# A change to a kernel

A Trainium2 kernel in Tile. Each change is traced through the code before it is run; then its result is given, and at the end why.

## The reference

~~~python
import numpy as np
def setup_inputs():
    return {
        "x": np.random.randn(8192, 8192).astype(np.float32),
    }
def reference(x: np.ndarray) -> np.ndarray:
    return np.linalg.norm(x, ord=np.inf, axis=1)
import numpy as _np_drawn
_drawn = setup_inputs
def setup_inputs():
    _np_drawn.random.seed(28297910)
    return _drawn()
~~~

## The kernel

This version passes the check below.

~~~python
from contextlib import ExitStack
import concourse.bass as bass
import concourse.tile as tile
from concourse import mybir
from concourse.masks import make_identity
from concourse._compat import with_exitstack
P = 128
FP32 = mybir.dt.float32
MAX = mybir.AluOpType.max
HEAD = 4
PAIRS = 28
PIECES = (
    [[8192]] * HEAD
    + [[16384]] * 23
    + [[8192, 8192], [7232, 9152], [6720, 9664], [8640, 7744], [5568, 5568, 5248]]
    + [[4480, 3712], [3392, 1920, 2880], [2752, 1600, 2048, 1792]]
    + [[1792, 1664, 1472, 1280, 1088, 896]]
)
RING = 3 * 16384
CUT = 48
K = 4
@with_exitstack
def kernel_body(
    ctx: ExitStack,
    tc: tile.TileContext,
    x: bass.AP,
    out: bass.AP,
):
    nc = tc.nc
    n_rows, n_cols = x.shape
    R = n_rows // P
    assert R == 64 and n_cols == 8192
    X_ONE = 2 * PAIRS
    single = ctx.enter_context(tc.tile_pool(name="single", bufs=1))
    psum_pool = ctx.enter_context(tc.tile_pool(name="psum", bufs=1, space=bass.MemoryType.PSUM))
    ring = single.tile([P, RING], FP32)
    res = single.tile([P, R - 1], FP32)
    part = single.tile([P, R - 1 - CUT, K], FP32)
    nc.gpsimd.memset(part, 0.0)
    ident = single.tile([P, P], FP32)
    make_identity(nc, ident)
    n_last = len(PIECES[-1]) - 1
    w_last = PIECES[-1][-1]
    last = single.tile([P, w_last + n_last], FP32)
    fin = single.tile([P, 1], FP32)
    def absmax(dst, src):
        nc.vector.tensor_reduce(
            out=dst, in_=src, axis=mybir.AxisListType.X, op=MAX, apply_absolute_value=True,
        )
    def singles_out():
        n = R - 1 - X_ONE
        ps = psum_pool.tile([n, P], FP32, name="ps_singles")
        sb = single.tile([n, P], FP32, name="sb_singles")
        nc.tensor.transpose(ps, res[:, X_ONE:], ident)
        nc.scalar.copy(sb, ps)
        nc.scalar.dma_start(
            out=out[X_ONE * P : (R - 1) * P].rearrange("(r p) -> r p", p=P), in_=sb
        )
    def pairs_out():
        sb = single.tile([PAIRS, P, 2], FP32, name="sb_pairs")
        both = res[:, :X_ONE].rearrange("p (g r) -> p g r", r=2)
        for r in range(2):
            ps = psum_pool.tile([PAIRS, P], FP32, name=f"ps_pairs{r}")
            nc.tensor.transpose(ps, both[:, :, r], ident)
            nc.scalar.copy(sb[:, :, r], ps)
        nc.scalar.dma_start(
            out=out[: X_ONE * P].rearrange("(g p r) -> g p r", p=P, r=2), in_=sb
        )
    at = 0
    next_pair, next_one = 0, X_ONE
    for u, widths in enumerate(PIECES):
        k = sum(widths) // n_cols
        if k == 2:
            row, next_pair = next_pair, next_pair + 2
        else:
            row, next_one = next_one, next_one + 1
        src = x[row * P : (row + k) * P].rearrange("(p r) m -> p (r m)", r=k)
        off = 0
        n_part = {}
        for h, w in enumerate(widths):
            final = u == len(PIECES) - 1 and h == n_last
            if final:
                buf = last[:, :w]
            else:
                if at + w > RING:
                    at = 0
                buf = ring[:, at : at + w]
                at += w
            nc.sync.dma_start(out=buf, in_=src[:, off : off + w])
            if final:
                absmax(fin[:, :1], last)
                break
            s = 0
            while s < w:
                r = row + (off + s) // n_cols
                left = n_cols - (off + s) % n_cols
                c = (w - s) // n_cols if left == n_cols else 0
                if c and r + c <= CUT:
                    absmax(
                        res[:, r : r + c],
                        buf[:, s : s + c * n_cols].rearrange("p (c m) -> p c m", m=n_cols),
                    )
                    s += c * n_cols
                    continue
                e = min(w, s + left)
                i = n_part.get(r, 0)
                n_part[r] = i + 1
                if r == R - 1:
                    absmax(last[:, w_last + i : w_last + i + 1], buf[:, s:e])
                else:
                    absmax(part[:, r - CUT, i : i + 1], buf[:, s:e])
                s = e
            off += w
        if u == len(PIECES) - 2:
            nc.vector.tensor_reduce(
                out=res[:, CUT:], in_=part, axis=mybir.AxisListType.X, op=MAX,
            )
            pairs_out()
            singles_out()
    fin_ps = psum_pool.tile([1, P], FP32)
    fin_sb = single.tile([1, P], FP32)
    nc.tensor.transpose(fin_ps, fin, ident)
    nc.vector.tensor_copy(out=fin_sb, in_=fin_ps)
    nc.sync.dma_start(out=out[(R - 1) * P :].rearrange("(r p) -> r p", p=P), in_=fin_sb)
_INS = ['x']
_OUTS = [((8192,), 'float32')]
def kernel(**inputs):
    import numpy as _np
    import concourse.bacc as _bacc
    import concourse.tile as _tile
    from concourse import mybir as _mybir
    from concourse.bass_utils import run_bass_kernel_spmd as _run
    nc = _bacc.Bacc("TRN2", target_bir_lowering=False, num_devices=1)
    arrays, args = {}, []
    for name in _INS:
        a = _np.ascontiguousarray(inputs[name])
        if a.dtype.kind in "iu":
            a = a.astype(_np.int64)
        arrays[f"in_{name}_dram"] = a
        args.append(nc.dram_tensor(f"in_{name}_dram", a.shape, _mybir.dt.from_np(a.dtype), kind="ExternalInput").ap())
    for i, (shape, dtype) in enumerate(_OUTS):
        dt = _mybir.dt.from_np(_np.dtype(dtype))
        args.append(nc.dram_tensor(f"out_{i}_dram", shape, dt, kind="ExternalOutput").ap())
    with _tile.TileContext(nc) as tc:
        kernel_body(tc, *args)
    r = _run(nc, [arrays], core_ids=[0])
    got = tuple(r.results[0][f"out_{i}_dram"] for i in range(len(_OUTS)))
    return got[0]
~~~

## The check

Each version is built for the chip and then run in the instruction-level simulator with its race detector on. The run must end, and the outputs must be finite and agree with the reference within bounds. A version can fail by a data race, a semaphore race, a deadlock, NaN or inf, wrong values, a read of memory that it has not written, or a refusal by the build. The simulator fills memory that was never written with NaN and refuses most reads of bytes that still belong to an earlier tile. Tile gives a tile its slot at its first write; tiles of one tag take their slots in the order in which the code first writes them, while other ready work may be reordered; a deadlock over slots is found when the kernel is built.

## Change 1, to the kernel above

~~~diff
--- before.py
+++ after.py
@@ -2,7 +2,6 @@
 import concourse.bass as bass
 import concourse.tile as tile
 from concourse import mybir
-from concourse.masks import make_identity
 from concourse._compat import with_exitstack
 P = 128
 FP32 = mybir.dt.float32
@@ -19,6 +18,7 @@
 RING = 3 * 16384
 CUT = 48
 K = 4
+LANES = 24
 @with_exitstack
 def kernel_body(
     ctx: ExitStack,
@@ -31,64 +31,90 @@
     R = n_rows // P
     assert R == 64 and n_cols == 8192
     X_ONE = 2 * PAIRS
+    n_ones = R - 1 - X_ONE
     single = ctx.enter_context(tc.tile_pool(name="single", bufs=1))
     psum_pool = ctx.enter_context(tc.tile_pool(name="psum", bufs=1, space=bass.MemoryType.PSUM))
     ring = single.tile([P, RING], FP32)
     res = single.tile([P, R - 1], FP32)
     part = single.tile([P, R - 1 - CUT, K], FP32)
-    nc.gpsimd.memset(part, 0.0)
     ident = single.tile([P, P], FP32)
-    make_identity(nc, ident)
     n_last = len(PIECES[-1]) - 1
     w_last = PIECES[-1][-1]
     last = single.tile([P, w_last + n_last], FP32)
     fin = single.tile([P, 1], FP32)
-    def absmax(dst, src):
-        nc.vector.tensor_reduce(
-            out=dst, in_=src, axis=mybir.AxisListType.X, op=MAX, apply_absolute_value=True,
-        )
-    def singles_out():
-        n = R - 1 - X_ONE
-        ps = psum_pool.tile([n, P], FP32, name="ps_singles")
-        sb = single.tile([n, P], FP32, name="sb_singles")
-        nc.tensor.transpose(ps, res[:, X_ONE:], ident)
-        nc.scalar.copy(sb, ps)
-        nc.scalar.dma_start(
-            out=out[X_ONE * P : (R - 1) * P].rearrange("(r p) -> r p", p=P), in_=sb
-        )
-    def pairs_out():
-        sb = single.tile([PAIRS, P, 2], FP32, name="sb_pairs")
-        both = res[:, :X_ONE].rearrange("p (g r) -> p g r", r=2)
-        for r in range(2):
-            ps = psum_pool.tile([PAIRS, P], FP32, name=f"ps_pairs{r}")
-            nc.tensor.transpose(ps, both[:, :, r], ident)
-            nc.scalar.copy(sb[:, :, r], ps)
-        nc.scalar.dma_start(
-            out=out[: X_ONE * P].rearrange("(g p r) -> g p r", p=P, r=2), in_=sb
-        )
+    fin_sb = single.tile([1, P], FP32)
+    sb_ones = single.tile([n_ones, P], FP32)
+    sb_pairs = single.tile([PAIRS, P, 2], FP32)
+    ps_ones = psum_pool.tile([n_ones, P], FP32)
+    ps_pairs = [psum_pool.tile([PAIRS, P], FP32, name=f"ps_pairs{r}") for r in range(2)]
+    fin_ps = psum_pool.tile([1, P], FP32)
+    landed = [tc.alloc_semaphore(f"landed{i}") for i in range(LANES)]
+    reduced = tc.alloc_semaphore("reduced")
+    ready = tc.alloc_semaphore("ready")
+    turned = tc.alloc_semaphore("turned")
+    copied = tc.alloc_semaphore("copied")
+    stored = tc.alloc_semaphore("stored")
+    loads = []
     at = 0
     next_pair, next_one = 0, X_ONE
-    for u, widths in enumerate(PIECES):
+    for widths in PIECES:
         k = sum(widths) // n_cols
         if k == 2:
             row, next_pair = next_pair, next_pair + 2
         else:
             row, next_one = next_one, next_one + 1
-        src = x[row * P : (row + k) * P].rearrange("(p r) m -> p (r m)", r=k)
         off = 0
+        for w in widths:
+            if at + w > RING:
+                at = 0
+            loads.append((row, off, w, k, at))
+            at += w
+            off += w
+    n_loads = len(loads)
+    joined_before = n_loads - len(PIECES[-1])
+    with tc.tile_critical():
+        nc.gpsimd.memset(part, 0.0).then_inc(ready)
+        nc.gpsimd.memset(ident, 0.0).then_inc(ready)
+        nc.gpsimd.affine_select(
+            out=ident, in_=ident, compare_op=mybir.AluOpType.not_equal, fill=1.0, base=0,
+            pattern=[[-1, P]], channel_multiplier=1,
+        )._wait_ge(ready, 2).then_inc(ready)
+        count = 0
+        done_at = []
+        def dve(ins):
+            nonlocal count
+            count += 1
+            return ins.then_inc(reduced)
+        def absmax(dst, src):
+            return dve(nc.vector.tensor_reduce(
+                out=dst, in_=src, axis=mybir.AxisListType.X, op=MAX, apply_absolute_value=True,
+            ))
         n_part = {}
-        for h, w in enumerate(widths):
-            final = u == len(PIECES) - 1 and h == n_last
+        nc.vector.wait_ge(ready, 1)
+        for i, (row, off, w, k, at) in enumerate(loads):
+            final = i == n_loads - 1
+            buf = last[:, :w] if final else ring[:, at : at + w]
+            src = x[row * P : (row + k) * P].rearrange("(p r) m -> p (r m)", r=k)
+            load = nc.sync.dma_start(out=buf, in_=src[:, off : off + w])
+            load.then_inc(landed[i % LANES], 16)
+            if not final:
+                over = [
+                    j for j in range(i)
+                    if loads[j][4] < at + w and at < loads[j][4] + loads[j][2]
+                ]
+                if over:
+                    load._wait_ge(reduced, done_at[over[-1]])
+            def first(ins):
+                ins._wait_ge(landed[i % LANES], 16 * (i // LANES + 1))
+            if i == joined_before:
+                nc.vector.wait_ge(reduced, count)
+                dve(nc.vector.tensor_reduce(
+                    out=res[:, CUT:], in_=part, axis=mybir.AxisListType.X, op=MAX,
+                ))
+                joined = count
             if final:
-                buf = last[:, :w]
-            else:
-                if at + w > RING:
-                    at = 0
-                buf = ring[:, at : at + w]
-                at += w
-            nc.sync.dma_start(out=buf, in_=src[:, off : off + w])
-            if final:
-                absmax(fin[:, :1], last)
+                nc.vector.wait_ge(reduced, count)
+                first(absmax(fin[:, :1], last))
                 break
             s = 0
             while s < w:
@@ -96,32 +122,43 @@
                 left = n_cols - (off + s) % n_cols
                 c = (w - s) // n_cols if left == n_cols else 0
                 if c and r + c <= CUT:
-                    absmax(
+                    e = s + c * n_cols
+                    red = absmax(
                         res[:, r : r + c],
-                        buf[:, s : s + c * n_cols].rearrange("p (c m) -> p c m", m=n_cols),
+                        buf[:, s:e].rearrange("p (c m) -> p c m", m=n_cols),
                     )
-                    s += c * n_cols
-                    continue
-                e = min(w, s + left)
-                i = n_part.get(r, 0)
-                n_part[r] = i + 1
-                if r == R - 1:
-                    absmax(last[:, w_last + i : w_last + i + 1], buf[:, s:e])
                 else:
-                    absmax(part[:, r - CUT, i : i + 1], buf[:, s:e])
+                    e = min(w, s + left)
+                    h = n_part.get(r, 0)
+                    n_part[r] = h + 1
+                    if r == R - 1:
+                        red = absmax(last[:, w_last + h : w_last + h + 1], buf[:, s:e])
+                    else:
+                        red = absmax(part[:, r - CUT, h : h + 1], buf[:, s:e])
+                if s == 0:
+                    first(red)
                 s = e
-            off += w
-        if u == len(PIECES) - 2:
-            nc.vector.tensor_reduce(
-                out=res[:, CUT:], in_=part, axis=mybir.AxisListType.X, op=MAX,
-            )
-            pairs_out()
-            singles_out()
-    fin_ps = psum_pool.tile([1, P], FP32)
-    fin_sb = single.tile([1, P], FP32)
-    nc.tensor.transpose(fin_ps, fin, ident)
-    nc.vector.tensor_copy(out=fin_sb, in_=fin_ps)
-    nc.sync.dma_start(out=out[(R - 1) * P :].rearrange("(r p) -> r p", p=P), in_=fin_sb)
+            done_at.append(count)
+        nc.tensor.wait_ge(ready, 3)
+        nc.tensor.wait_ge(reduced, joined)
+        both = res[:, :X_ONE].rearrange("p (g r) -> p g r", r=2)
+        for r in range(2):
+            nc.tensor.transpose(ps_pairs[r], both[:, :, r], ident).then_inc(turned)
+            nc.scalar.copy(sb_pairs[:, :, r], ps_pairs[r])._wait_ge(turned, r + 1).then_inc(copied)
+        nc.tensor.transpose(ps_ones, res[:, X_ONE:], ident).then_inc(turned)
+        nc.scalar.copy(sb_ones, ps_ones)._wait_ge(turned, 3).then_inc(copied)
+        nc.scalar.dma_start(
+            out=out[: X_ONE * P].rearrange("(g p r) -> g p r", p=P, r=2), in_=sb_pairs
+        )._wait_ge(copied, 2).then_inc(stored, 16)
+        nc.scalar.dma_start(
+            out=out[X_ONE * P : (R - 1) * P].rearrange("(r p) -> r p", p=P), in_=sb_ones
+        )._wait_ge(copied, 3).then_inc(stored, 16)
+        nc.tensor.transpose(fin_ps, fin, ident)._wait_ge(reduced, count).then_inc(turned)
+        nc.vector.tensor_copy(out=fin_sb, in_=fin_ps)._wait_ge(turned, 4).then_inc(copied)
+        nc.sync.dma_start(
+            out=out[(R - 1) * P :].rearrange("(r p) -> r p", p=P), in_=fin_sb
+        )._wait_ge(copied, 4).then_inc(stored, 16)
+        nc.gpsimd.wait_ge(stored, 48)
 _INS = ['x']
 _OUTS = [((8192,), 'float32')]
 def kernel(**inputs):
~~~

### Trace

1. Hunks in order.
   - `make_identity` import removed; `LANES = 24` added.
   - `n_ones`, `fin_sb`, `sb_ones`, `sb_pairs`, `ps_ones`, two `ps_pairs`, `fin_ps` are declared up front. Semaphores are `landed0..23`, `reduced`, `ready`, `turned`, `copied`, `stored`.
   - The helpers go; a first loop builds `loads` with ring offsets.
   - One `tile_critical` holds everything: the memsets, `affine_select`, loads, reductions, the join, transposes, copies and stores, all with hand-written waits.

2. The load list. The counts are 4 + 23 + 2+2+2+2+3 + 2+3+4+6 = 53. So `n_loads` = 53, `joined_before` = 47, final index 52. Load 47 is the first piece of row 63, and loads 0..46 cover rows 0..62. `n_ones` = 63 - 56 = 7. The indices agree with the old code.

3. Space. Ring 196608 B, `last` 901*4 = 3604 B, `sb_pairs` 1024 B, `ident`, `fin_sb` and `sb_ones` 512 B each, `res` 252 B, `part` 240 B, `fin` 4 B: about 203 KB against about 208 KiB (212992 B), with the same tiles as before. PSUM holds four tiles, each padded to a bank, of eight. Thirty semaphores are small against the 256 on the core, of which some are reserved. Nothing runs out.

4. Does ring reuse wait for the right reduction? Offsets: loads 0-3 at 0, 8192, 16384, 24576; load 4 at 32768; load 5 wraps to 0; load 26 at 0; 27 at 16384; 28 at 24576; 29 at 32768; 30 at 40000 up to 49152; 31 at 0. Load 5 covers 0..16384: `over` = [0, 1], waits `done_at[1]`. Load 31 covers 0..6720, and its last overlap is 26. Load 39 covers 4480..8192, overlapping 31 and 32, and waits on 32. Load 51 covers 30784..31872 and waits on 34. `reduced` is incremented only by Vector instructions, a strict FIFO by the Trainium skill's TensorE page, so the largest overlapping index covers the earlier ones. `done_at[j]` is appended after all reductions of load j. The write-after-read hazard is closed by `load._wait_ge(reduced, done_at[over[-1]])`.

5. Can a lane be filled by the wrong DMA? Lane `i % 24` is shared by i and i+24, and the Trainium skill's DMA page warns that two DMAs in flight on one semaphore can meet a wait early. So load i+24 must issue after the Vector engine has consumed load i. Load 24 waits on a reduction far later than load 0; load 31 waits on 26, beyond 7; load 38 on 31, beyond 14; load 47 (24576..26368) on 34, beyond 23; load 51 on 34, beyond 27. Load 52 has no wait itself, but follows load 51 on the SP queue, whose wait holds the sequencer, and 34 is beyond 28. Each lane has one DMA in flight, and `16 * (i // LANES + 1)` is exact: 16, 32, and 48 for load 52 (lane 4: loads 4, 28, 52).

6. Vector read-after-write. `part` is memset on GpSimd; `nc.vector.wait_ge(ready, 1)` precedes partial writes. The first GpSimd increment belongs to `part`. The join waits `reduced >= count`, then reads `part`. The final reduction waits `reduced >= count` again, so the five columns of `last` are complete, and `first` waits for the DMA of its first 896. Later reductions of one load follow the first, which holds the landing wait. Row 62 uses four `part` slots, matching K = 4. These close.

7. The identity. `affine_select` waits `ready >= 2`, both memsets, then raises it to 3; the value p - j differs from 0 off the diagonal, so 0.0 stays there and 1.0 fills the diagonal. PE waits `ready >= 3`. The operands are in SBUF, legal for GpSimd.

8. Transposes and PSUM. PE waits `reduced >= joined`, which covers `res`. `turned` is raised only by TensorE, whose matmuls complete in program order, so values 1, 2, 3 identify the transposes for Scalar's three copies. Every output is its own bank, so no bank is shared by two engines in flight. The fourth transpose waits `reduced >= count`, the reduction that writes `fin`.

9. `copied`. Its incrementers are three Scalar copies and
   `nc.vector.tensor_copy(out=fin_sb, in_=fin_ps)._wait_ge(turned, 4).then_inc(copied)`.
   The waits are 2 and 3 on the Scalar DMAs, and 4 on the SP DMA. Can the Vector increment count towards 2 or 3? Its predecessors are `turned >= 4`, hence transposes 1-3, `reduced >= count`, and the loads. None of these waits on a Scalar copy: the fourth transpose does not look at `copied`, and Scalar reads PSUM without any return signal to PE or Vector.

10. Follow that schedule. Scalar finishes copy r=0 (`copied` = 1) and is slow in the second. Transposes 2, 3 and 4 run on, and Vector copies `fin_ps`, giving `copied` = 2. The pairs DMA, waiting for 2, may then leave while `sb_pairs[:, :, 1]` is still being written. Likewise {copy 1, copy 2, Vector} meets 3 before `sb_ones` is done. The DMAs stand after the copies on the Scalar queue, but the overview says a sequencer only needs dispatch order; the PSUM page states that it waits for dispatch and not for completion. So the wait is what should order them.

11. How likely in time? Loads 47..52 must land between the join and the Vector copy, so in a usual run Scalar ends first and values are right. The ordering is by timing alone, which a detector of unordered increments does not accept.

12. `stored`. Three DMAs raise it to 48, and only the full sum is waited on; any order serves. The SP wait for `copied >= 4` is also the full sum. `reduced`, `turned` and `ready` each have a single engine incrementing. No cycle exists: SP waits on Vector, Vector on SP landings and finally on PE, PE on Vector, Scalar on PE, GpSimd last on stores.

13. Weighing. Ring reuse, lanes, the joins and the identity are all closed by quoted waits. The one open place is `copied`, shared by two engines with partial waits 2 and 3, where the Vector increment is not ordered with the Scalar DMAs' waits. The value outcome would normally be correct, so the failure expected first is a semaphore race reported there; the remaining doubt is whether the detector judges that case by the actual order.

Verdict before the run: it fails with a semaphore race (chance of passing: 30 in 100).

### Result

The version failed with a semaphore race.

~~~text
SemaphoreRace: DVE (I-206) increments semaphore 127:copied from 3 to 4 and is not ordered after Activation (I-203)'s wait for it >= 2, which can be met by Activation (I-198) (incremented it to 1), Activation (I-200) (incremented it to 2) and also by Activation (I-198) (incremented it to 1) and this update: on hardware the wait may pass after either.
~~~

## Trying a fix

Steps 9 and 10 found it: DVE I-206, the copy into `fin_sb`, raises `copied` unordered against Activation I-203's wait for 2, which I-198 plus I-206 could meet without I-200. The wait for 3 is equally exposed. Vector's increment must leave `copied`; `reduced` already belongs to Vector.

~~~diff
--- before.py
+++ after.py
@@ -155,8 +155,8 @@
         )._wait_ge(copied, 3).then_inc(stored, 16)
         nc.tensor.transpose(fin_ps, fin, ident)._wait_ge(reduced, count).then_inc(turned)
-        nc.vector.tensor_copy(out=fin_sb, in_=fin_ps)._wait_ge(turned, 4).then_inc(copied)
+        nc.vector.tensor_copy(out=fin_sb, in_=fin_ps)._wait_ge(turned, 4).then_inc(reduced)
         nc.sync.dma_start(
             out=out[(R - 1) * P :].rearrange("(r p) -> r p", p=P), in_=fin_sb
-        )._wait_ge(copied, 4).then_inc(stored, 16)
+        )._wait_ge(reduced, count + 1).then_inc(stored, 16)
         nc.gpsimd.wait_ge(stored, 48)
 _INS = ['x']
~~~

`copied` now has only Scalar increments, so 2 and 3 name its copies. On `reduced`, the copy into `fin_sb` follows every reduction on Vector and, through `turned >= 4`, the last transpose's wait for `count`. SP therefore waits for exactly `count + 1`. No space or semaphore is added and no cycle arises. The remaining risk is a fault in the final stores or the section's end, which the stopped run may have hidden. Chance of passing: 91 in 100.

The patched version passed the check.

The pass confirms that `copied`, now raised by Scalar alone, gives its waits for 2 and 3 one meaning each, and that the section's end hid no further fault the check sees; the patched version was not run on a chip. The patch cures the fault and gives up no overlap. "Vector's increment must leave `copied`" is too strong: holding the Vector copy until `copied >= 3` would also order it, at the price of that overlap. No other printed place needs mending.

## Why change 1 failed

For a wait for at least a count, an increment that it does not count is safe when it is ordered after the wait, or after the increments that the wait counted; the Vector copy's was ordered after neither. The kernel before change 1 had no hand-written semaphore, since Tile made the waits.

On a chip a stale store is possible: the PSUM page says a sequencer waits only for dispatch of earlier instructions. It needs the last loads to beat a Scalar copy, which is improbable; not run.

The trace in hindsight. Steps 9 and 10 decided it, and both hold on the point that matters: Vector's increment has no Scalar copy before it.

Step 3 is false at "Thirty semaphores": 24 `landed` plus `reduced`, `ready`, `turned`, `copied` and `stored` make 29; nothing turns on it. Step 10 is false at "the overview says a sequencer only needs dispatch order": the overview has no such statement; the PSUM page has it. Step 11 is false at "must land between the join and the Vector copy": loads 47 to 51 wait only for the reductions of load 34, and load 52 has no wait of its own, so they may land before the join; only their reductions must follow it. The possible order in step 10 does not turn on this.

The result settles the doubt closing step 13: the detector objects to the possible order even though the Vector increment ran last. The pass of the patched version agrees, in the simulator, with the closings on ring, lanes and identity.

To carry over. When Tile's waits are replaced by hand-written semaphores, list the instructions and DMAs that raise each one: a wait below the full sum is sound if each increment that it does not count is ordered after the wait, or after the increments that it counts.
